# A change to a kernel

A Trainium2 kernel in Tile. Each change is traced through the code before it is run; then its result is given, and at the end why.

## The inputs

From the reference program:

~~~python
D_MODEL = 2048
BATCH = 1
SEQ = 256
DEPTH = 1
MEM_LEN = 256
EPS = 1e-6
NEG_INF = -1e30
D_FF = 5632
MIX_WIDTH = D_MODEL
GLA_WIDTH = MIX_WIDTH // 2
MOBA_WIDTH = MIX_WIDTH - GLA_WIDTH
GLA_HEADS = 4
GLA_DV = GLA_WIDTH // GLA_HEADS
GLA_DK = GLA_DV // 2
GLA_QK = GLA_HEADS * GLA_DK
GLA_GATE_RANK = 16
GLA_GATE_TAU = 16.0
GLA_CHUNK = 64
MOBA_DH = 128
MOBA_HEADS = MOBA_WIDTH // MOBA_DH
MOBA_BLOCK = 256
MOBA_TOPK = 3
MOBA_QCHUNK = 32
XATTN_HEADS = 4
XATTN_DH = 128
XATTN_WIDTH = XATTN_HEADS * XATTN_DH
IN_SPLITS = (GLA_QK, GLA_QK, GLA_WIDTH, GLA_WIDTH, GLA_GATE_RANK, MOBA_WIDTH, MOBA_WIDTH, MOBA_WIDTH)
W_IN_COLS = sum(IN_SPLITS)
kernel_name = "hymba_gla_moba_macaron_layer"
_drawn_inputs = setup_inputs
def setup_inputs(seed: int = 0) -> dict:
    key = jax.random.key(seed)
    ks = jax.random.split(key, 32)
    L = DEPTH
    def w(k, shape, fan_in):
        return jax.random.normal(k, shape, jnp.float32) * (fan_in ** -0.5)
    def gain(k, shape):
        return 1.0 + 0.05 * jax.random.normal(k, shape, jnp.float32)
    return {
        "x": jax.random.normal(ks[0], (BATCH, SEQ, D_MODEL), jnp.float32),
        "mem": jax.random.normal(ks[1], (BATCH, MEM_LEN, D_MODEL), jnp.float32),
        "ffn1_norm": gain(ks[2], (L, D_MODEL)),
        "ffn1_w_gate": w(ks[3], (L, D_MODEL, D_FF), D_MODEL),
        "ffn1_w_up": w(ks[4], (L, D_MODEL, D_FF), D_MODEL),
        "ffn1_w_down": w(ks[5], (L, D_FF, D_MODEL), D_FF),
        "mix_norm": gain(ks[6], (L, D_MODEL)),
        "w_in": w(ks[7], (L, D_MODEL, W_IN_COLS), D_MODEL),
        "gla_w_gate2": w(ks[8], (L, GLA_GATE_RANK, GLA_QK), GLA_GATE_RANK),
        "gla_b_gate2": 0.1 * jax.random.normal(ks[9], (L, GLA_QK), jnp.float32),
        "gla_out_norm": gain(ks[10], (L, GLA_DV)),
        "moba_q_norm": gain(ks[11], (L, MOBA_DH)),
        "moba_k_norm": gain(ks[12], (L, MOBA_DH)),
        "w_out": w(ks[13], (L, MIX_WIDTH, D_MODEL), MIX_WIDTH),
        "xattn_norm": gain(ks[14], (L, D_MODEL)),
        "mem_norm": gain(ks[15], (L, D_MODEL)),
        "xattn_w_q": w(ks[16], (L, D_MODEL, XATTN_WIDTH), D_MODEL),
        "xattn_w_kv": w(ks[17], (L, D_MODEL, 2 * XATTN_WIDTH), D_MODEL),
        "xattn_w_o": w(ks[18], (L, XATTN_WIDTH, D_MODEL), XATTN_WIDTH),
        "xattn_q_norm": gain(ks[19], (L, XATTN_DH)),
        "xattn_k_norm": gain(ks[20], (L, XATTN_DH)),
        "ffn2_norm": gain(ks[21], (L, D_MODEL)),
        "ffn2_w_gate": w(ks[22], (L, D_MODEL, D_FF), D_MODEL),
        "ffn2_w_up": w(ks[23], (L, D_MODEL, D_FF), D_MODEL),
        "ffn2_w_down": w(ks[24], (L, D_FF, D_MODEL), D_FF),
    }
def setup_inputs(seed=0):
    import zlib
    import numpy as np
    out = dict(_drawn_inputs(seed))
    spreads = {}
    factors = {'gla_b_gate2': 3.53,
     'gla_out_norm': 2.865,
     'moba_q_norm': 8.0,
     'moba_k_norm': 8.0,
     'xattn_norm': 8.0,
     'mem_norm': 8.0,
     'xattn_q_norm': 8.0,
     'xattn_k_norm': 8.0,
     'ffn2_norm': 3.029}
    for name, (base, spread) in spreads.items():
        noise = np.random.default_rng([zlib.crc32(name.encode()), seed]).standard_normal(out[name].shape)
        drawn = base * np.exp(spread * noise) if base else spread * noise
        out[name] = __import__('jax').numpy.asarray(drawn.astype(out[name].dtype))
    for name, factor in factors.items():
        out[name] = (out[name] * factor).astype(out[name].dtype)
    return out
~~~

## The kernel

This version passes the check below.

~~~python
import collections
from contextlib import ExitStack, contextmanager
import concourse.bass as bass
import concourse.tile as tile
from concourse import mybir
from concourse.masks import make_identity
from concourse._compat import with_exitstack
F32 = mybir.dt.float32
F32R = mybir.dt.float32r
BF16 = mybir.dt.bfloat16
AF = mybir.ActivationFunctionType
ALU = mybir.AluOpType
AX = mybir.AxisListType
PSUM = bass.MemoryType.PSUM
P = 128
D = 2048
T = 256
M = 256
NT = T // P
KC = D // P
DFF = 5632
NB = 512
EPS = 1e-6
NEG = -1e30
GH = 4
GDK = 128
GDV = 256
GQK = GH * GDK
GW = GH * GDV
RANK = 16
TAU = 16.0
CH = 64
NCH = T // CH
BH = 8
DH = 128
XH = 4
XW = XH * DH
OFF_Q, OFF_K, OFF_V, OFF_R = 0, GQK, 2 * GQK, 2 * GQK + GW
OFF_LR = OFF_R + GW
OFF_MQ = OFF_LR + RANK
OFF_MK = OFF_MQ + BH * DH
OFF_MV = OFF_MK + BH * DH
RAWS = 3
HIS = 6
T2K = 7
KINDS = "NSNSNSNN"
@with_exitstack
def hymba_layer(ctx: ExitStack, tc: tile.TileContext, x, mem, ffn1_norm, ffn1_w_gate, ffn1_w_up,
                ffn1_w_down, mix_norm, w_in, gla_w_gate2, gla_b_gate2, gla_out_norm, moba_q_norm,
                moba_k_norm, w_out, xattn_norm, mem_norm, xattn_w_q, xattn_w_kv, xattn_w_o,
                xattn_q_norm, xattn_k_norm, ffn2_norm, ffn2_w_gate, ffn2_w_up, ffn2_w_down, out):
    nc = tc.nc
    x, mem, out = x[0], mem[0], out[0]
    w1g, w1u, w1d = ffn1_w_gate[0], ffn1_w_up[0], ffn1_w_down[0]
    w2g, w2u, w2d = ffn2_w_gate[0], ffn2_w_up[0], ffn2_w_down[0]
    w_in, w_out = w_in[0], w_out[0]
    w_q, w_kv, w_o = xattn_w_q[0], xattn_w_kv[0], xattn_w_o[0]
    const = ctx.enter_context(tc.tile_pool(name="const", bufs=1))
    wp = ctx.enter_context(tc.tile_pool(name="wp", bufs=RAWS))
    act = ctx.enter_context(tc.tile_pool(name="act", bufs=1))
    small = ctx.enter_context(tc.tile_pool(name="small", bufs=2))
    pools = {}
    @contextmanager
    def phase(name, n_mm):
        with tc.tile_pool(name=f"mm{name}", bufs=n_mm, space=PSUM) as mm, \
                tc.tile_pool(name=f"aux{name}", bufs=8 - n_mm, space=PSUM) as aux, \
                tc.tile_pool(name=f"tmp{name}", bufs=2) as tmp, \
                tc.tile_pool(name=f"own{name}", bufs=1) as own:
            pools.update(mm=mm, aux=aux, tmp=tmp, own=own)
            yield
    count = [0]
    def nm(s):
        count[0] += 1
        return f"{s}_{count[0]}"
    x_sb = act.tile([P, NT, D], F32, tag="x", name="x_sb")
    norms = [ffn1_norm, mix_norm, xattn_norm, mem_norm, ffn2_norm]
    G1, GMIX, GX, GMEM, G2 = range(5)
    graw = const.tile([P, P], F32, name="graw")
    nc.sync.dma_start(graw[:KC, :], ffn1_norm.rearrange("o (c p) -> (o c) p", p=P))
    for t in range(NT):
        nc.sync.dma_start(x_sb[:, t, :NB], x[t * P:(t + 1) * P, :NB])
    warm = small.tile([P, 48], F32, tag="warm", name="warm", bufs=1)[:, :1]
    nc.vector.memset(warm, 0.0)
    nc.scalar.activation(warm, warm, AF.Silu)
    ident = const.tile([P, P], F32, name="ident")
    make_identity(nc, ident)
    gT1 = const.tile([P, 32], F32, name="gT1")[:, :KC]
    gT2 = const.tile([P, 96], F32, name="gT2")[:, :4 * KC + 4]
    gT = [gT1] + [gT2[:, i * KC:(i + 1) * KC] for i in range(4)]
    g_mq, g_mk, g_xq, g_xk = (gT2[:, 4 * KC + i:4 * KC + i + 1] for i in range(4))
    def turn_gains(src, dst, ps):
        n = src.shape[0]
        nc.tensor.transpose(ps[:, :n], src, ident[:n, :n])
        nc.scalar.activation(dst, ps[:, :n], AF.Copy)
    def aux_tile(shape):
        n = 1
        for s in shape[1:]:
            n *= s
        t = pools["aux"].tile([P, NB], F32, tag="aux", name=nm("aux"))[:, :n]
        if len(shape) == 3:
            t = t.rearrange("p (a b) -> p a b", a=shape[1])
        return t
    def act_tile(shape, tag, dtype=F32):
        return act.tile(shape, dtype, tag=tag, name=nm(tag))
    def own_tile(shape, tag, dtype=F32):
        return pools["own"].tile(shape, dtype, tag=tag, name=nm(tag))
    def tmp_tile(shape, tag, bufs=2, dtype=F32):
        return pools["tmp"].tile(shape, dtype, tag=tag, name=nm(tag), bufs=bufs)
    def half_kb(shape=(P, NB)):
        return tmp_tile(list(shape), "t2k", 8 if "mix" in pools else T2K)
    ahead = {}
    def raw_tile():
        return wp.tile([P, 4, NB], F32, tag="raw", name=nm("raw"))
    def load_raw(k0, c0, w, n=NB, step=4):
        raw = raw_tile()[:, :step, :n]
        nc.sync.dma_start(raw, w[k0 * P:(k0 + step) * P, c0:c0 + n].rearrange("(k p) n -> p k n", p=P))
        return raw
    def take_raw(k0, c0, w, n=NB, step=4):
        key = id(w), k0, c0
        return ahead.pop(key) if key in ahead else load_raw(k0, c0, w, n, step)
    def load_pair(k0, c0, wg, wu):
        raw = raw_tile()
        for dst, w in ((raw[:, 1:3, :], wg), (raw[:, 0:4:3, :], wu)):
            nc.sync.dma_start(dst, w[k0 * P:(k0 + 2) * P, c0:c0 + NB].rearrange("(k p) n -> p k n", p=P))
        return raw
    def split_to(hi, lo, src):
        nc.scalar.activation(hi, src, AF.Copy)
        nc.vector.tensor_tensor(lo, src, hi.bitcast(F32), op=ALU.subtract)
    def split_raw(raw):
        k, n = raw.shape[1:]
        bufs = 3 if "mix" in pools else HIS
        hi, lo = (tmp_tile([P, 2, NB], tag, bufs, F32R)[:, :k, :n] for tag in ("whi", "wlo"))
        split_to(hi, lo, raw)
        return [(hi[:, i, :], lo[:, i, :]) for i in range(k)]
    def mm3(p, a, w, start, stop):
        nc.tensor.matmul(p, a[0], w[0], start=start, stop=False)
        nc.tensor.matmul(p, a[0], w[1], start=False, stop=False)
        nc.tensor.matmul(p, a[1], w[0], start=False, stop=stop)
    def bank(n=NB):
        return pools["mm"].tile([P, NB], F32, tag="mm", name=nm("mm"))[:, :n]
    class Block:
        def __init__(self, a, w, c0, nk, done, w_k0=0, n=NB):
            self.a, self.w, self.c0, self.nk, self.w_k0, self.n = a, w, c0, nk, w_k0, n
            self.done = done
            self.ps = [bank(n) for _ in range(NT)]
        def step(self, k0, nk=4):
            hi, lo = self.a
            k2 = k0
            while k2 < k0 + nk:
                raw = take_raw(self.w_k0 + k2, self.c0, self.w, self.n, min(4, k0 + nk - k2))
                for i in range(0, raw.shape[1], 2):
                    ws = split_raw(raw[:, i:i + 2])
                    for t in range(NT):
                        s = slice(t * P, (t + 1) * P)
                        for k, w in enumerate(ws, k2 + i):
                            mm3(self.ps[t], (hi[:, k, s], lo[:, k, s]), w, k == 0,
                                k == self.nk - 1)
                k2 += raw.shape[1]
            pump()
            if k0 + nk == self.nk:
                self.done(self.ps)
    class Pair:
        def __init__(self, a, wg, wu, c0):
            self.a, self.wg, self.wu, self.c0 = a, wg, wu, c0
            self.p = {n: bank() for n in ("p1", "r6", "r7", "p2", "r5", "r3", "q4")}
            self.left = {n: KINDS.count("S") + (0 if n in ("p1", "r6", "r7") else 1) *
                         KINDS.count("N") for n in self.p}
            self.total = dict(self.left)
        def add(self, name, a, w, last):
            first = self.total[name] == self.left[name] and name not in self.begun
            self.begun.add(name)
            mm3(self.p[name], a, w, first, last and self.left[name] == 1)
            if last:
                self.left[name] -= 1
        begun = None
        def step(self, q):
            if self.begun is None:
                self.begun = set()
            a = self.a
            raw = load_pair(2 * q, self.c0, self.wg, self.wu)
            g, u2 = raw[:, 1:3], raw[:, 3:4]
            if KINDS[q] == "N":
                gs, us = split_raw(g), split_raw(raw[:, 0:4:3])
                for name, t, ws in (("p2", 0, gs), ("q4", 1, gs), ("r3", None, us), ("r5", 1, us)):
                    for i, w in enumerate(ws):
                        x = a.diff(2 * q + i) if t is None else a.plain(t, 2 * q + i)
                        self.add(name, x, w, i == 1)
            else:
                sa, sb = (tmp_tile([P, 2, NB], "st") for _ in range(2))
                nc.vector.tensor_tensor(sa, raw[:, 1:4:2], raw[:, 0:1].to_broadcast([P, 2, NB]),
                                        op=ALU.add)
                nc.vector.tensor_tensor(sb[:, 0:1], sa[:, 0:1], u2, op=ALU.add)
                nc.vector.tensor_tensor(sb[:, 1, :], sb[:, 0, :], raw[:, 2, :], op=ALU.add)
                gs, (us,) = split_raw(g), split_raw(u2)
                sums = split_raw(sa) + split_raw(sb)
                e, o = 2 * q, 2 * q + 1
                for name, x, w in (("p1", a.plain(0, e), gs[0]), ("p2", a.plain(0, o), gs[1]),
                                   ("r3", a.comb(3, q), us),
                                   ("r5", a.comb(0, q), sums[0]), ("r7", a.comb(2, q), sums[1]),
                                   ("r6", a.comb(1, q), sums[2]), ("q4", a.plain(1, o), sums[3])):
                    self.add(name, x, w, True)
            pump()
        def early(self):
            self.p1, self.v2, self.v3 = half_kb(), half_kb(), half_kb()
            nc.scalar.activation(self.p1, self.p["p1"], AF.Copy)
            nc.vector.tensor_tensor(self.v2, self.p["r6"], self.p1, op=ALU.subtract)
            nc.vector.tensor_tensor(self.v3, self.p["r7"], self.v2, op=ALU.add)
        def gates(self):
            c = half_kb()
            nc.vector.tensor_tensor(c, self.p["p2"], self.p1, op=ALU.add)
            yield c
            c = half_kb()
            nc.vector.tensor_tensor(c, self.p["q4"], self.v3, op=ALU.subtract)
            yield c
        def ups(self):
            c = self.v2
            nc.vector.tensor_tensor(c, self.p["r3"], c, op=ALU.add)
            nc.vector.tensor_tensor(c, self.p["r5"], c, op=ALU.add)
            yield c
            c = self.v3
            nc.vector.tensor_tensor(c, self.p["r5"], c, op=ALU.add)
            yield c
    behind = collections.deque()
    def pump():
        while behind:
            try:
                next(behind[0])
                return
            except StopIteration:
                behind.popleft()
    def drain():
        while behind:
            pump()
    def run_blocks(specs, late=False, gap=4):
        specs = list(specs)
        if late:
            pair = [Block(*sp) for sp in specs[:2]]
            for b in pair:
                for k in range(0, b.nk - gap, gap):
                    b.step(k, gap)
            drain()
            for b in pair:
                b.step(b.nk - gap, gap)
            specs = specs[2:]
        for sp in specs:
            b = Block(*sp)
            for k in range(0, b.nk, 4):
                b.step(k)
    def rsqrt_of(ss, n, tag):
        shape = list(ss.shape)
        v = small.tile(shape, F32, tag="v", name=nm("v"))
        r = small.tile(shape, F32, tag=tag + "r", name=nm("r"))
        q = small.tile(shape, F32, tag="q", name=nm("q"))
        nc.vector.tensor_scalar(v, ss, 1.0 / n, EPS, op0=ALU.mult, op1=ALU.add)
        nc.scalar.activation(r, v, AF.Sqrt)
        nc.vector.reciprocal(r, r)
        nc.vector.tensor_tensor(q, r, r, op=ALU.mult)
        nc.vector.tensor_tensor(q, q, v, op=ALU.mult)
        nc.vector.tensor_scalar(q, q, -0.5, 1.5, op0=ALU.mult, op1=ALU.add)
        nc.vector.tensor_tensor(r, r, q, op=ALU.mult)
        return r
    def sumsq(src, dst):
        junk = tmp_tile([P, NB], "junk", 1, BF16)
        n = src.shape[-1]
        nc.scalar.activation(junk[:, :n], src, AF.Square, accum_out=dst)
    def norm_block(c, j, t, gi, hi, lo, ss, pt=None):
        pt = aux_tile([P, 4, P]) if pt is None else pt.rearrange("p (a b) -> p a b", a=4)
        for i in range(4):
            nc.tensor.transpose(pt[:, i, :], c[:, i * P:(i + 1) * P], ident)
        xg = tmp_tile([P, 4, P], "xg", 2 if "mix" in pools else 3)
        g = gT[gi][:, 4 * j:4 * j + 4]
        nc.vector.tensor_tensor(xg, pt, g[:, :, None].to_broadcast([P, 4, P]), op=ALU.mult)
        s = (slice(None), slice(4 * j, 4 * j + 4), slice(t * P, (t + 1) * P))
        split_to(hi[s], lo[s], xg)
        sumsq(c, ss[:, t, j:j + 1])
        return xg
    def finish_norm(ss):
        tot = small.tile([P, NT], F32, tag="sst", name=nm("sst"))
        nc.vector.tensor_reduce(tot, ss, axis=AX.X, op=ALU.add)
        return rsqrt_of(tot, D, "n")
    class Normed:
        def __init__(self, gi, pairs=False):
            self.gi, self.pairs, self.hi = gi, pairs, None
        def begin(self):
            self.hi, self.lo = (act_tile([P, KC, T], tag, F32R) for tag in ("xhi", "xlo"))
            self.ss = small.tile([P, NT, 4], F32, tag="ss", name=nm("ss"))
            if self.pairs:
                self.s = [q for q in range(KC // 2) if KINDS[q] == "S"]
                self.n = [q for q in range(KC // 2) if KINDS[q] == "N"]
                self.e = [own_tile([P, len(self.s), 4, P], t, F32R) for t in ("eh", "el")]
                self.d = [own_tile([P, len(self.n), 2, P], t, F32R) for t in ("dh", "dl")]
        def block(self, j, spare=(None, None)):
            if self.hi is None:
                self.begin()
            x = [norm_block(x_sb[:, t, j * NB:(j + 1) * NB], j, t, self.gi, self.hi, self.lo,
                            self.ss, spare[t]) for t in range(NT)]
            if self.pairs:
                for q in (2 * j, 2 * j + 1):
                    self.sums(q, [y[:, 2 * q - 4 * j:2 * q - 4 * j + 2, :] for y in x])
            if j == 3:
                self.rstd = finish_norm(self.ss)
        def sums(self, q, x):
            f = tmp_tile([P, 4, P], "xg", 3)
            if KINDS[q] == "S":
                for out, x0, x1 in ((f[:, 0], x[1][:, 0], x[1][:, 1]),
                                    (f[:, 1], x[0][:, 0], f[:, 0]),
                                    (f[:, 2], x[1][:, 0], x[0][:, 0]),
                                    (f[:, 3], x[0][:, 1], f[:, 1])):
                    nc.vector.tensor_tensor(out, x0, x1, op=ALU.subtract)
                i = self.s.index(q)
                split_to(self.e[0][:, i], self.e[1][:, i], f)
            else:
                f = f[:, :2]
                nc.vector.tensor_tensor(f, x[0], x[1], op=ALU.subtract)
                i = self.n.index(q)
                split_to(self.d[0][:, i], self.d[1][:, i], f)
        def plain(self, t, k):
            s = slice(t * P, (t + 1) * P)
            return self.hi[:, k, s], self.lo[:, k, s]
        def comb(self, c, q):
            return tuple(e[:, self.s.index(q), c] for e in self.e)
        def diff(self, k):
            return tuple(d[:, self.n.index(k // 2), k % 2] for d in self.d)
        def behind(self, j):
            self.block(j)
            yield
        def __iter__(self):
            return iter((self.hi, self.lo))
    def ffn(a, wg, wu, wd, after):
        for b0, b1 in ((0, 4), (4, 8), (8, 11)):
            nk = 4 * (b1 - b0)
            hh = act_tile([P, KC, T], "bighi", F32R)
            hl = act_tile([P, KC, T], "biglo", F32R)
            def turn(b, h):
                for t in range(NT):
                    pt = aux_tile([P, 4, P])
                    for i in range(4):
                        nc.tensor.transpose(pt[:, i, :], h[t][:, i * P:(i + 1) * P], ident)
                    s = (slice(None), slice(4 * (b - b0), 4 * (b - b0) + 4),
                         slice(t * P, (t + 1) * P))
                    split_to(hh[s], hl[s], pt)
                    if t == 0:
                        yield
                yield
            sg = {}
            def gate_done(ps):
                for t in range(NT):
                    sg[t] = half_kb()
                    nc.scalar.activation(sg[t], ps[t], AF.Silu, scale=a.rstd[:, t:t + 1])
            def up_done(ps):
                h = [half_kb() for _ in range(NT)]
                for t in range(NT):
                    nc.vector.scalar_tensor_tensor(h[t], ps[t], a.rstd[:, t:t + 1], sg[t],
                                                   op0=ALU.mult, op1=ALU.mult)
                behind.append(turn(0, h))
            if b0 == 0:
                run_blocks([(a, wg, 0, KC, gate_done), (a, wu, 0, KC, up_done)], late=True)
            for b in range(max(b0, 1), b1):
                pair = Pair(a, wg, wu, b * NB)
                for q in range(KC // 2):
                    pair.step(q)
                    if q == KINDS.rindex("S"):
                        pair.early()
                h = []
                for t, (g, u) in enumerate(zip(list(pair.gates()), list(pair.ups()))):
                    r = a.rstd[:, t:t + 1]
                    nc.scalar.activation(g, g, AF.Silu, scale=r)
                    nc.vector.scalar_tensor_tensor(u, u, r, g, op0=ALU.mult, op1=ALU.mult)
                    h.append(u)
                behind.append(turn(b, h))
            def down_done(j):
                def f(ps):
                    for t in range(NT):
                        c = x_sb[:, t, j * NB:(j + 1) * NB]
                        nc.vector.scalar_tensor_tensor(c, ps[t], 0.5, c, op0=ALU.mult, op1=ALU.add)
                        if b1 == 11:
                            after(j, t)
                return f
            run_blocks([((hh, hl), wd, j * NB, nk, down_done(j), 4 * b0) for j in range(4)],
                       late=True)
    phases = [phase("a", 7)]
    phases[0].__enter__()
    def next_phase(name, n_mm):
        phases.pop().__exit__(None, None, None)
        phases.append(phase(name, n_mm))
        phases[0].__enter__()
    turn_gains(graw[:KC, :], gT1, bank())
    n1 = Normed(G1, True)
    def load_x(j):
        nc.sync.dma_start(x_sb[:, :, j * NB:(j + 1) * NB],
                          x[:, j * NB:(j + 1) * NB].rearrange("(t p) n -> p t n", p=P))
    def start():
        for j in range(1, 4):
            n1.block(j)
            yield
    def load_st(k0):
        raw = ahead[id(w1g), k0, 0] = tmp_tile([P, 2, NB], "st")
        nc.sync.dma_start(raw, w1g[k0 * P:(k0 + 2) * P, :NB].rearrange("(k p) n -> p k n", p=P))
    load_st(0)
    load_x(1)
    load_st(2)
    load_x(2)
    ahead[id(w1g), 4, 0] = load_raw(4, 0, w1g)
    load_x(3)
    ahead[id(w1g), 8, 0] = load_raw(8, 0, w1g)
    n1.block(0, (bank(), bank()))
    behind.append(start())
    pump()
    graw2 = half_kb()[:4 * KC + 4, :P]
    for i, g in enumerate(norms[1:]):
        nc.gpsimd.dma_start(graw2[i * KC:(i + 1) * KC, :], g.rearrange("o (c p) -> (o c) p", p=P))
    for i, g in enumerate((moba_q_norm, moba_k_norm, xattn_q_norm, xattn_k_norm)):
        nc.gpsimd.dma_start(graw2[4 * KC + i:4 * KC + i + 1, :], g)
    def other_gains():
        turn_gains(graw2, gT2, aux_tile([P, NB]))
        yield
    behind.append(other_gains())
    n2 = Normed(GMIX)
    def after1(j, t):
        if t == NT - 1:
            behind.append(n2.behind(j))
    ffn(n1, w1g, w1u, w1d, after1)
    next_phase("b", 4)
    pools["mix"] = True
    m_cum = pools["own"].tile([P, P], F32R, name="m_cum")
    m_tail = pools["own"].tile([P, P], F32R, name="m_tail")
    m_ch = pools["own"].tile([P, P], F32R, name="m_ch")[:, :2]
    mask = tmp_tile([P, P], "at", 4)
    nc.gpsimd.memset(mask, 1.0 / TAU)
    nc.gpsimd.affine_select(out=mask, in_=mask, compare_op=ALU.is_ge, fill=0.0, base=0,
                            pattern=[[1, P]], channel_multiplier=-1)
    nc.gpsimd.memset(mask[:CH, CH:], 0.0)
    nc.gpsimd.tensor_copy(m_cum, mask)
    mask = tmp_tile([P, P], "at", 4)
    nc.gpsimd.memset(mask, 1.0 / TAU)
    nc.gpsimd.affine_select(out=mask, in_=mask, compare_op=ALU.is_gt, fill=0.0, base=0,
                            pattern=[[-1, P]], channel_multiplier=1)
    nc.gpsimd.memset(mask[CH:, :CH], 0.0)
    nc.gpsimd.tensor_copy(m_tail, mask)
    mask = tmp_tile([P, P], "at", 4)[:, :2]
    nc.gpsimd.memset(mask, 0.0)
    nc.gpsimd.memset(mask[:CH, 0:1], 1.0 / TAU)
    nc.gpsimd.memset(mask[CH:, 1:2], 1.0 / TAU)
    nc.gpsimd.tensor_copy(m_ch, mask)
    early = own_tile([P, BH, T], "s8d")
    bg = early[:, 0:2].rearrange("p a b -> p (a b)")
    nc.sync.dma_start(bg, gla_b_gate2.to_broadcast([P, GQK]))
    go = pools["own"].tile([P, GDV], F32, name="go")
    nc.sync.dma_start(go, gla_out_norm.to_broadcast([P, GDV]))
    wg2 = early[:RANK, 2:4].rearrange("p a b -> p (a b)")
    nc.sync.dma_start(wg2, gla_w_gate2[0])
    oh = act_tile([P, KC, T], "bighi", F32R)
    ol = act_tile([P, KC, T], "biglo", F32R)
    v_sb = own_tile([P, NT, GW], "s8a")
    rg = own_tile([P, NT, GW], "s8b")
    qkT = own_tile([P, 2, GH, T], "s8c")
    ktail = own_tile([P, NT, GQK], "s4a")
    decay = own_tile([P, GH, P // GH], "decay")[:, :, :NCH]
    E = {}
    def scaled(dst, ps, rstd):
        for t in range(NT):
            nc.scalar.activation(dst(t), ps[t], AF.Copy, scale=rstd[:, t:t + 1])
    def v_done(j):
        return lambda ps: scaled(lambda t: v_sb[:, t, j * NB:(j + 1) * NB], ps, n2.rstd)
    R_CUTS = (0, 344, 688, GW)
    def r_done(j):
        c0, c1 = R_CUTS[j], R_CUTS[j + 1]
        def f(ps):
            if j == 2:
                lr = tmp_tile([P, NT, RANK], "S", 6)
                for t in range(NT):
                    nc.vector.tensor_scalar(lr[:, t, :], ps[t][:, c1 - c0:], n2.rstd[:, t:t + 1],
                                            None, op0=ALU.mult)
                behind.append(gates(lr))
            for t in range(NT):
                nc.scalar.activation(rg[:, t, c0:c1], ps[t][:, :c1 - c0], AF.Silu,
                                     scale=n2.rstd[:, t:t + 1])
                if j == 1:
                    c = rg[:, t, :].rearrange("p (h n) -> p h n", h=GH)
                    nc.gpsimd.tensor_tensor(c, c, go[:, None, :].to_broadcast([P, GH, GDV]),
                                            op=ALU.mult)
        return f
    def gates(lr):
        lrT = tmp_tile([RANK, NT, P], "S", 6)
        la = [tmp_tile([P, GQK], "t2k", 8, F32R) for _ in range(NT)]
        ll = own_tile([P, NT, GQK], "s4b", F32R)
        pt = aux_tile([P, NT, P])
        for t in range(NT):
            nc.tensor.transpose(pt[:RANK, t, :], lr[:, t, :], ident)
        nc.vector.tensor_copy(lrT, pt[:RANK])
        yield
        z = [tmp_tile([P, GQK], "xg") for _ in range(NT)]
        e = ktail
        for t in range(NT):
            pz = aux_tile([P, GQK])
            nc.tensor.matmul(pz, lrT[:, t, :], wg2, start=True, stop=True)
            nc.vector.tensor_tensor(z[t], pz, bg, op=ALU.add)
            nc.vector.scalar_tensor_tensor(e[:, t, :], z[t], -1.0, z[t], op0=ALU.mult, op1=ALU.min)
        yield
        nc.scalar.activation(e, e, AF.Exp)
        nc.scalar.activation(e, e, AF.Ln, bias=1.0)
        yield
        for t in range(NT):
            nc.vector.scalar_tensor_tensor(z[t], z[t], 0.0, e[:, t, :], op0=ALU.min,
                                           op1=ALU.subtract)
            split_to(la[t], ll[:, t, :], z[t])
        yield
        for t in range(NT):
            pb = aux_tile([P, GQK])
            nc.tensor.matmul(pb, m_cum, la[t], start=True, stop=False)
            nc.tensor.matmul(pb, m_cum, ll[:, t, :], start=False, stop=True)
            E["q", t] = half_kb()
            E["k", t] = half_kb()
            E["t", t] = half_kb()
            nc.scalar.activation(E["q", t], pb, AF.Exp)
            nc.scalar.activation(E["k", t], pb, AF.Exp, scale=-1.0)
            pb = aux_tile([P, GQK])
            nc.tensor.matmul(pb, m_tail, la[t], start=True, stop=False)
            nc.tensor.matmul(pb, m_tail, ll[:, t, :], start=False, stop=True)
            nc.scalar.activation(E["t", t], pb, AF.Exp)
            yield
        pd = aux_tile([P, GH, NCH])
        for h in range(GH):
            for t in range(NT):
                for i, src in enumerate((la[t], ll[:, t, :])):
                    nc.tensor.matmul(pd[:, h, 2 * t:2 * t + 2], src[:, h * GDK:(h + 1) * GDK],
                                     m_ch, start=i == 0, stop=i == 1)
        nc.scalar.activation(decay, pd, AF.Exp)
        yield
    def turn4(src, dst):
        for t in range(NT):
            pt = aux_tile([P, 4, P])
            for i in range(4):
                nc.tensor.transpose(pt[:, i, :], src[t][:, i * P:(i + 1) * P], ident)
            nc.vector.tensor_copy(dst[:, :, t * P:(t + 1) * P], pt)
        yield
    def q_done(ps):
        qd = [tmp_tile([P, GQK], "xg") for _ in range(NT)]
        rq = small.tile([P, NT], F32, tag="rq", name=nm("rq"))
        nc.vector.tensor_scalar(rq, n2.rstd, GDK ** -0.5, None, op0=ALU.mult)
        for t in range(NT):
            nc.vector.scalar_tensor_tensor(qd[t], ps[t], rq[:, t:t + 1], E["q", t], op0=ALU.mult,
                                           op1=ALU.mult)
        behind.append(turn4(qd, qkT[:, 0]))
    def k_done(ps):
        ki = [tmp_tile([P, GQK], "xg") for _ in range(NT)]
        for t in range(NT):
            r = n2.rstd[:, t:t + 1]
            nc.vector.scalar_tensor_tensor(ki[t], ps[t], r, E["k", t], op0=ALU.mult, op1=ALU.mult)
            nc.vector.scalar_tensor_tensor(ktail[:, t, :], ps[t], r, E["t", t], op0=ALU.mult,
                                           op1=ALU.mult)
        behind.append(turn4(ki, qkT[:, 1]))
        behind.append(gla())
    def gla():
        S, at, o = {}, {}, {}
        def first(h):
            for c in range(NCH - 1):
                t, r = divmod(c, 2)
                rows = slice(r * CH, (r + 1) * CH)
                pu = aux_tile([P, GDV])
                nc.tensor.matmul(pu, ktail[rows, t, h * GDK:(h + 1) * GDK],
                                 v_sb[rows, t, h * GDV:(h + 1) * GDV], start=True, stop=True)
                S[h, c + 1] = tmp_tile([P, GDV], "S", 6)
                if c == 0:
                    nc.vector.tensor_copy(S[h, 1], pu)
                else:
                    nc.vector.scalar_tensor_tensor(S[h, c + 1], S[h, c], decay[:, h, c:c + 1], pu,
                                                   op0=ALU.mult, op1=ALU.add)
            for t in range(NT):
                s = slice(t * P, (t + 1) * P)
                pa = aux_tile([P, P])
                nc.tensor.matmul(pa, qkT[:, 1, h, s], qkT[:, 0, h, s], start=True, stop=True)
                a = at[h, t] = tmp_tile([P, P], "at", 4)
                nc.gpsimd.memset(a[:CH, CH:], 0.0)
                nc.gpsimd.memset(a[CH:, :CH], 0.0)
                nc.scalar.activation(a[:CH, :CH], pa[:CH, :CH], AF.Copy)
                nc.scalar.activation(a[CH:, CH:], pa[CH:, CH:], AF.Copy)
                nc.gpsimd.affine_select(out=a, in_=a, compare_op=ALU.is_ge, fill=0.0, base=0,
                                        pattern=[[1, P]], channel_multiplier=-1)
        def second(h):
            po = aux_tile([P, NT, GDV])
            ss = small.tile([P, NT], F32, tag="gss", name=nm("gss"))
            for t in range(NT):
                nc.tensor.matmul(po[:, t, :], at[h, t], v_sb[:, t, h * GDV:(h + 1) * GDV],
                                 start=t == 0, stop=False, skip_group_check=True)
                for r in range(2):
                    c = 2 * t + r
                    if c:
                        nc.tensor.matmul(po[r * CH:(r + 1) * CH, t, :],
                                         qkT[:, 0, h, c * CH:(c + 1) * CH], S[h, c],
                                         start=False, stop=c == NCH - 1, skip_group_check=True)
            for t in range(NT):
                sumsq(po[:, t, :], ss[:, t:t + 1])
            ro = rsqrt_of(ss, GDV, "o")
            for t in range(NT):
                o[h, t] = tmp_tile([P, GDV], "o", 3)
                nc.vector.scalar_tensor_tensor(o[h, t], po[:, t, :], ro[:, t:t + 1],
                                               rg[:, t, h * GDV:(h + 1) * GDV],
                                               op0=ALU.mult, op1=ALU.mult)
        def third(h):
            pt = aux_tile([P, 2, T])
            for i in range(2):
                for t in range(NT):
                    nc.tensor.transpose(pt[:, i, t * P:(t + 1) * P],
                                        o[h, t][:, i * P:(i + 1) * P], ident)
            split_to(oh[:, 2 * h:2 * h + 2, :], ol[:, 2 * h:2 * h + 2, :], pt)
        for i in range(GH + 2):
            if i < GH:
                first(i)
                yield
            if 0 <= i - 2 < GH:
                third(i - 2)
                yield
            if 0 <= i - 1 < GH:
                second(i - 1)
                yield
    def head_norm(ps, rstd, gain, dst, then=None):
        qs = [half_kb() for _ in range(NT)]
        scaled(lambda t: qs[t], ps, rstd)
        for t in range(NT):
            sq = tmp_tile([P, NB], "xg")
            nc.scalar.activation(sq, qs[t], AF.Square)
            ss = small.tile([P, 4], F32, tag="hss", name=nm("hss"))
            nc.vector.tensor_reduce(ss, sq.rearrange("p (h n) -> p h n", h=4), axis=AX.X,
                                    op=ALU.add)
            r = rsqrt_of(ss, DH, "h")
            q3 = qs[t].rearrange("p (h n) -> p h n", h=4)
            nc.vector.tensor_tensor(q3, q3, r[:, :, None].to_broadcast([P, 4, DH]), op=ALU.mult)
        def turn():
            yield
            for t in range(NT):
                pt = aux_tile([P, 4, P])
                for i in range(4):
                    nc.tensor.transpose(pt[:, i, :], qs[t][:, i * P:(i + 1) * P], ident)
                nc.vector.tensor_scalar(dst[:, :, t * P:(t + 1) * P], pt, gain, None, op0=ALU.mult)
            yield
        behind.append(turn())
        if then is not None:
            behind.append(then)
    def softmax_rows(p, segs):
        sums = small.tile([P, 2], F32, tag="sums", name=nm("sums"))
        for i, s in enumerate(segs):
            m = small.tile([P, 1], F32, tag="mx", name=nm("mx"))
            nc.vector.tensor_reduce(m, p[:, s], axis=AX.X, op=ALU.max, negate=True)
            nc.scalar.activation(p[:, s], p[:, s], AF.Exp, bias=m, accum_out=sums[:, i:i + 1])
        nc.vector.reciprocal(sums, sums)
        for i, s in enumerate(segs):
            nc.vector.tensor_scalar(p[:, s], p[:, s], sums[:, i:i + 1], None, op0=ALU.mult)
    mixer = {}
    def moba_scores(heads):
        pT = mixer["pT"]
        p = {}
        def turn(h):
            pt = aux_tile([P, 3, P])
            for i in range(3):
                nc.tensor.transpose(pt[:, i, :], p[h][:, i, :], ident)
            nc.vector.tensor_copy(pT[:, h % 5], pt)
        for h in heads:
            psx = aux_tile([P, 3 * P])
            nc.tensor.matmul(psx[:, :P], mixer["mqT"][:, h, :P], mixer["mkT"][:, h, :P], start=True,
                             stop=True)
            nc.tensor.matmul(psx[:, P:], mixer["mqT"][:, h, P:], mixer["mkT"][:, h, :], start=True,
                             stop=True)
            p[h] = half_kb((P, 4, P))
            pf = p[h].rearrange("p a b -> p (a b)")
            nc.scalar.activation(pf[:, :3 * P], psx, AF.Copy, scale=DH ** -0.5)
            diag = p[h].rearrange("p (a b) n -> p a b n", a=2)[:, :, 0, :]
            nc.gpsimd.affine_select(out=diag, in_=diag, compare_op=ALU.is_ge, fill=NEG, base=0,
                                    pattern=[[0, 2], [-1, P]], channel_multiplier=1)
            softmax_rows(pf, (slice(0, P), slice(P, 3 * P)))
            if h - 1 in p:
                turn(h - 1)
            yield
        turn(heads[-1])
        yield
    def moba_out(heads):
        mv, pT = mixer["mv"], mixer["pT"]
        for h in heads:
            po = aux_tile([P, T])
            nc.tensor.matmul(po, mv[:, 0, h * DH:(h + 1) * DH], pT[:, h % 5, 0:2, :], start=True,
                             stop=False, skip_group_check=True)
            nc.tensor.matmul(po[:, P:], mv[:, 1, h * DH:(h + 1) * DH], pT[:, h % 5, 2, :],
                             start=False, stop=True, skip_group_check=True)
            split_to(oh[:, 8 + h, :], ol[:, 8 + h, :], po)
    def moba_second():
        it = moba_scores(range(4, 8))
        for h in range(4):
            moba_out([h])
            next(it)
            yield
        yield from it
    def mq_done(j):
        def f(ps):
            if j == 0:
                mixer["mqT"] = own_tile([P, BH, T], "s8d")
            head_norm(ps, n2.rstd, g_mq, mixer["mqT"][:, 4 * j:4 * j + 4, :])
        return f
    def mk_done(j):
        def f(ps):
            if j == 0:
                drain()
                mixer["mkT"] = own_tile([P, BH, T], "s8c")
                mixer["pT"] = own_tile([P, 5, 3, P], "s8b")
            head_norm(ps, n2.rstd, g_mk, mixer["mkT"][:, 4 * j:4 * j + 4, :],
                      moba_scores(range(4)) if j == 0 else None)
        return f
    def mv_done(j):
        def f(ps):
            if j == 0:
                drain()
                mixer["mv"] = own_tile([P, NT, BH * DH], "s8a")
            scaled(lambda t: mixer["mv"][:, t, j * NB:(j + 1) * NB], ps, n2.rstd)
            if j == 0:
                behind.append(moba_second())
        return f
    def in_block(off, done, n=NB):
        return (n2, w_in, off, KC, done, 0, n)
    def r_block(j):
        n = R_CUTS[j + 1] - R_CUTS[j] + (RANK if j == 2 else 0)
        return in_block(OFF_R + R_CUTS[j], r_done(j), n)
    run_blocks([r_block(2), in_block(OFF_V, v_done(0)), in_block(OFF_V + NB, v_done(1)),
                r_block(0), r_block(1), in_block(OFF_Q, q_done), in_block(OFF_K, k_done),
                in_block(OFF_MQ, mq_done(0)), in_block(OFF_MQ + NB, mq_done(1)),
                in_block(OFF_MK, mk_done(0)), in_block(OFF_MK + NB, mk_done(1)),
                in_block(OFF_MV, mv_done(0)), in_block(OFF_MV + NB, mv_done(1))], late=True)
    class Halves:
        def __init__(self, tags):
            self.parts = [own_tile([P, 8, M], t, F32R) for t in tags]
        def __getitem__(self, i):
            p, k, s = i
            if isinstance(k, slice):
                return self.parts[k.start // 8][p, k.start % 8:k.start % 8 + k.stop - k.start, s]
            return self.parts[k // 8][p, k % 8, s]
    memory = {}
    def moba_last():
        for h in (4, 6):
            moba_out([h, h + 1])
            yield
    def mem_norm_steps():
        def load(j):
            mb = [half_kb() for _ in range(NT)]
            for t in range(NT):
                nc.sync.dma_start(mb[t], mem[t * P:(t + 1) * P, j * NB:(j + 1) * NB])
            return mb
        mb = load(0)
        yield
        am = memory["a"] = Halves(("s8b", "s8c")), Halves(("s8d", "s8a"))
        ss = small.tile([P, NT, 4], F32, tag="ssm", name=nm("ss"))
        for j in range(4):
            nxt = load(j + 1) if j < 3 else None
            for t in range(NT):
                norm_block(mb[t], j, t, GMEM, *am, ss)
            mb = nxt
            yield
        memory["rstd"] = finish_norm(ss)
    n3 = Normed(GX)
    def add_done(n, j, more=None):
        def f(ps):
            for t in range(NT):
                c = x_sb[:, t, j * NB:(j + 1) * NB]
                nc.vector.tensor_tensor(c, ps[t], c, op=ALU.add)
            behind.append(n.behind(j))
            if more is not None:
                behind.append(more())
        return f
    drain()
    behind.append(moba_last())
    run_blocks([((oh, ol), w_out, j * NB, KC, add_done(n3, j, mem_norm_steps if j == 1 else None))
                for j in range(4)], late=True)
    drain()
    am = memory["a"]
    xqT = own_tile([P, XH, T], "s4a")
    xkT = own_tile([P, XH, M], "s4b")
    xpv = act_tile([P, 6, 2, T], "bighi")
    xv = xpv[:, 4:].rearrange("p a b c -> p a (b c)")
    xo = act_tile([P, 2, XH, T], "biglo", F32R)
    xo_h, xo_l = xo[:, 0], xo[:, 1]
    def read_scores():
        p = {}
        def turn(h):
            pt = aux_tile([P, 2, T])
            for t in range(NT):
                for k in range(2):
                    nc.tensor.transpose(pt[:, k, t * P:(t + 1) * P], p[h][:, 2 * t + k, :], ident)
            nc.vector.tensor_copy(xpv[:, h], pt)
        for h in range(XH):
            psx = aux_tile([P, NT, M])
            for t in range(NT):
                nc.tensor.matmul(psx[:, t, :], xqT[:, h, t * P:(t + 1) * P], xkT[:, h, :],
                                 start=True, stop=True)
            p[h] = half_kb((P, 4, P))
            pf = p[h].rearrange("p a b -> p (a b)")
            nc.scalar.activation(pf, psx.rearrange("p a b -> p (a b)"), AF.Copy, scale=DH ** -0.5)
            softmax_rows(pf, (slice(0, M), slice(M, 2 * M)))
            if h:
                turn(h - 1)
            yield
        turn(XH - 1)
        yield
    def read_out(heads):
        for h in heads:
            po = aux_tile([P, T])
            for k in range(2):
                nc.tensor.matmul(po, xv[:, k, h * DH:(h + 1) * DH], xpv[:, h, k, :], start=k == 0,
                                 stop=k == 1)
            split_to(xo_h[:, h, :], xo_l[:, h, :], po)
        yield
    def xv_done(j):
        def f(ps):
            scaled(lambda t: xv[:, t, j * 2 * DH:(j + 1) * 2 * DH], ps, memory["rstd"])
            behind.append(read_out((2 * j, 2 * j + 1)))
        return f
    run_blocks([(am, w_kv, 0, KC, lambda ps: head_norm(ps, memory["rstd"], g_xk, xkT)),
                (n3, w_q, 0, KC, lambda ps: head_norm(ps, n3.rstd, g_xq, xqT, read_scores())),
                (am, w_kv, XW, KC, xv_done(0), 0, 2 * DH),
                (am, w_kv, XW + 2 * DH, KC, xv_done(1), 0, 2 * DH)])
    next_phase("c", 7)
    del pools["mix"]
    n4 = Normed(G2, True)
    run_blocks([((xo_h, xo_l), w_o, j * NB, XH, add_done(n4, j)) for j in range(4)], late=True,
               gap=2)
    def after2(j, t):
        nc.sync.dma_start(out[t * P:(t + 1) * P, j * NB:(j + 1) * NB],
                          x_sb[:, t, j * NB:(j + 1) * NB])
    ffn(n4, w2g, w2u, w2d, after2)
    phases.pop().__exit__(None, None, None)
_INS = ["x", "mem", "ffn1_norm", "ffn1_w_gate", "ffn1_w_up", "ffn1_w_down", "mix_norm", "w_in",
        "gla_w_gate2", "gla_b_gate2", "gla_out_norm", "moba_q_norm", "moba_k_norm", "w_out",
        "xattn_norm", "mem_norm", "xattn_w_q", "xattn_w_kv", "xattn_w_o", "xattn_q_norm",
        "xattn_k_norm", "ffn2_norm", "ffn2_w_gate", "ffn2_w_up", "ffn2_w_down"]
_OUTS = [((1, 256, 2048), "float32")]
def kernel(**inputs):
    import numpy as _np
    import concourse.bacc as _bacc
    import concourse.tile as _tile
    from concourse import mybir as _mybir
    from concourse.bass_utils import run_bass_kernel_spmd as _run
    nc = _bacc.Bacc("TRN2", target_bir_lowering=False, num_devices=1)
    arrays, args = {}, []
    for name in _INS:
        a = _np.ascontiguousarray(inputs[name])
        arrays[f"in_{name}_dram"] = a
        args.append(nc.dram_tensor(f"in_{name}_dram", a.shape, _mybir.dt.from_np(a.dtype), kind="ExternalInput").ap())
    for i, (shape, dtype) in enumerate(_OUTS):
        dt = _mybir.dt.from_np(_np.dtype(dtype))
        args.append(nc.dram_tensor(f"out_{i}_dram", shape, dt, kind="ExternalOutput").ap())
    with _tile.TileContext(nc) as tc:
        hymba_layer(tc, *args)
    r = _run(nc, [arrays], core_ids=[0])
    got = tuple(r.results[0][f"out_{i}_dram"] for i in range(len(_OUTS)))
    return got[0]
~~~

## The check

Each version is built for the chip and then run in the instruction-level simulator with its race detector on. The run must end, and the outputs must be finite and agree with the reference within bounds. A version can fail by a data race, a semaphore race, a deadlock, NaN or inf, wrong values, a read of memory that it has not written, or a refusal by the build. The simulator fills memory that was never written with NaN and refuses most reads of bytes that still belong to an earlier tile. Tile gives a tile its slot at its first write; tiles of one tag take their slots in the order in which the code first writes them, while other ready work may be reordered; a deadlock over slots is found when the kernel is built.

## Change 1, to the kernel above

~~~diff
--- before.py
+++ after.py
@@ -123,9 +123,10 @@
         for dst, w in ((raw[:, 1:3, :], wg), (raw[:, 0:4:3, :], wu)):
             nc.sync.dma_start(dst, w[k0 * P:(k0 + 2) * P, c0:c0 + NB].rearrange("(k p) n -> p k n", p=P))
         return raw
+    last, first = [], []
     def split_to(hi, lo, src):
-        nc.scalar.activation(hi, src, AF.Copy)
-        nc.vector.tensor_tensor(lo, src, hi.bitcast(F32), op=ALU.subtract)
+        return (nc.scalar.activation(hi, src, AF.Copy),
+                nc.vector.tensor_tensor(lo, src, hi.bitcast(F32), op=ALU.subtract))
     def split_raw(raw):
         k, n = raw.shape[1:]
         bufs = 3 if "mix" in pools else HIS
@@ -144,6 +145,11 @@
             self.done = done
             self.ps = [bank(n) for _ in range(NT)]
         def step(self, k0, nk=4):
+            with ExitStack() as stack:
+                while first:
+                    stack.enter_context(tc.issue_after(first.pop()))
+                self.products(k0, nk)
+        def products(self, k0, nk):
             hi, lo = self.a
             k2 = k0
             while k2 < k0 + nk:
@@ -271,7 +277,7 @@
         g = gT[gi][:, 4 * j:4 * j + 4]
         nc.vector.tensor_tensor(xg, pt, g[:, :, None].to_broadcast([P, 4, P]), op=ALU.mult)
         s = (slice(None), slice(4 * j, 4 * j + 4), slice(t * P, (t + 1) * P))
-        split_to(hi[s], lo[s], xg)
+        last[:] = [i.ins for i in split_to(hi[s], lo[s], xg)]
         sumsq(c, ss[:, t, j:j + 1])
         return xg
     def finish_norm(ss):
@@ -294,11 +300,13 @@
                 self.begin()
             x = [norm_block(x_sb[:, t, j * NB:(j + 1) * NB], j, t, self.gi, self.hi, self.lo,
                             self.ss, spare[t]) for t in range(NT)]
+            if j == 3:
+                self.rstd = finish_norm(self.ss)
+            return x
+        def all_sums(self, j, x):
             if self.pairs:
                 for q in (2 * j, 2 * j + 1):
                     self.sums(q, [y[:, 2 * q - 4 * j:2 * q - 4 * j + 2, :] for y in x])
-            if j == 3:
-                self.rstd = finish_norm(self.ss)
         def sums(self, q, x):
             f = tmp_tile([P, 4, P], "xg", 3)
             if KINDS[q] == "S":
@@ -322,7 +330,7 @@
         def diff(self, k):
             return tuple(d[:, self.n.index(k // 2), k % 2] for d in self.d)
         def behind(self, j):
-            self.block(j)
+            self.all_sums(j, self.block(j))
             yield
         def __iter__(self):
             return iter((self.hi, self.lo))
@@ -384,15 +392,17 @@
         phases.pop().__exit__(None, None, None)
         phases.append(phase(name, n_mm))
         phases[0].__enter__()
-    turn_gains(graw[:KC, :], gT1, bank())
     n1 = Normed(G1, True)
     def load_x(j):
         nc.sync.dma_start(x_sb[:, :, j * NB:(j + 1) * NB],
                           x[:, j * NB:(j + 1) * NB].rearrange("(t p) n -> p t n", p=P))
     def start():
+        y = x0
         for j in range(1, 4):
-            n1.block(j)
-            yield
+            n1.all_sums(j - 1, y)
+            y = n1.block(j)
+            yield
+        n1.all_sums(3, y)
     def load_st(k0):
         raw = ahead[id(w1g), k0, 0] = tmp_tile([P, 2, NB], "st")
         nc.sync.dma_start(raw, w1g[k0 * P:(k0 + 2) * P, :NB].rearrange("(k p) n -> p k n", p=P))
@@ -403,9 +413,11 @@
     ahead[id(w1g), 4, 0] = load_raw(4, 0, w1g)
     load_x(3)
     ahead[id(w1g), 8, 0] = load_raw(8, 0, w1g)
-    n1.block(0, (bank(), bank()))
+    with tc.manual_schedule(engines={nc.scalar.engine, nc.vector.engine}):
+        turn_gains(graw[:KC, :], gT1, bank())
+        x0 = n1.block(0, (bank(), bank()))
+    first.extend(last)
     behind.append(start())
-    pump()
     graw2 = half_kb()[:4 * KC + 4, :P]
     for i, g in enumerate(norms[1:]):
         nc.gpsimd.dma_start(graw2[i * KC:(i + 1) * KC, :], g.rearrange("o (c p) -> (o c) p", p=P))
~~~

### Trace

1. The diff in order.
- `last, first = [], []` are two Python lists in `hymba_layer`. `split_to` now returns its two instructions.
- `Block.step` becomes a wrapper that enters `tc.issue_after` for each entry of `first`, then calls `products`, which is the old body with `pump()` and `done`.
- `norm_block` stores `.ins` of its ScalarE and VectorE split instructions in `last`.
- `Normed.block` loses the sums, which move to `all_sums`. `finish_norm` comes before them and `x` is returned. This touches tag "xg" (3 slots), `e`/`d` (own eh, el, dh, dl) and small tags.
- `Normed.behind` calls both.
- `turn_gains(graw...)` moves below the x and weight loads: one mm bank, `gT1`.
- `start` shifts each block's sums one trip later.
- The opening work sits in `tc.manual_schedule` over ScalarE and VectorE. `first` receives `last`, and the early `pump()` goes.

2. Names. Does another `first` or `last` capture the new ones? `Pair.add` has a parameter `last` and a local `first`; `gla` defines its own `first(h)`. `Block.step` resolves `first` to the list of `hymba_layer`, which no later statement at that level rebinds. `last[:] =` mutates and does not bind a local. `x0` in `start` is a closure read at the first `next`, after `x0 = n1.block(...)`. The loop's `x0` in `sums` is local. All names resolve.

3. Without the early pump, are hi/lo columns written before the products that read them? With `late=True`, the gate Block steps k = 0, 4, 8.
- Step 0 reads chunks 0..3, written by `n1.block(0)`. Its pump emits `all_sums(0, x0)` and block 1.
- Step 4 reads chunks 4..7, written by block 1. Its pump emits the sums of 1 and block 2.
- Step 8 reads chunks 8..11, from block 2. Its pump emits the sums of 2 and block 3.
- The up Block's step 0 pumps `all_sums(3, y)`; `start` ends with StopIteration, and the same pump goes on to `other_gains`.
- Step 4 finishes that generator, `drain()` finds nothing left, and both k = 12 steps read chunks 12..15 from block 3.

Each write precedes its read in program order, so Tile tracks it as an ordinary dependency.

4. `rstd` and the sums. `gate_done` reads `a.rstd` at k = 12, after block 3 has set it. The first `Pair` comes after both Blocks, and `comb`/`diff` read e/d for q = 0..7. Sums 0,1 are in the first pump, 2,3 in the second, 4,5 in the third, 6,7 in the fourth. None is missing. In the second FFN, `n4.behind(j)` calls block then sums, and the late `run_blocks` of `w_o` leaves the last generator in `behind`. The next `run_blocks` in `ffn` starts with step(0), whose pump runs it, before the k = 12 chunks and before `rstd` is used. It is the same queue as before, with `finish_norm` merely ahead of the sums; it reads only `ss`, complete after four blocks.

5. Slots of "xg". Could holding x across a step starve the three slots? The order of first writes is x(0,t0), x(0,t1), f(q0), f(q1), x(1,t0), x(1,t1), f(q2), f(q3) and so on, exactly the old order. The two x tiles take two slots and f(q0) the third; f(q1) waits for f(q0)'s splits, which depend on neither f(q1) nor a later tile. Block 1's x tiles wait for sums 0 to finish reading. The products between them take whi, wlo and raw but no "xg". For block 3, x is held over the up Block's step 0 and then read. No circular wait forms. Is x ever read after its slot is reassigned? A release depends on all accessors, the delayed sums included.

6. PSUM. `turn_gains` takes one mm bank, block 0 takes two spare ones, and the two first Blocks take four: 1 + 2 + 4 = 7 = `n_mm`. The later blocks use the single aux bank, for one transpose group at a time, each read by the xg multiply. This order is unchanged. `turn_gains` still precedes `norm_block`'s read of `gT1`, and `ident` was made earlier, so moving it leaves no unwritten read.

7. The manual schedule. Inside it, ScalarE runs in code order: the gT1 copy, then for each t a hi copy and a Square. VectorE runs xg multiply, then lo subtract, twice. Their inputs are TensorE transposes of `graw` and `x_sb[:, t, :NB]`, and both DMAs are emitted earlier. Does an in-order constraint meet a producer that sits later? For t=0, multiply, copy, subtract, Square are each fed by something earlier. `junk` has one slot: the second Square waits for the first, ahead on the same engine. The TensorE transposes for t=1 write another bank and wait on none of these. No cycle follows.

8. `issue_after`. `first` holds the ScalarE copy and VectorE subtract of t = 1. Popping enters both contexts, and `products` runs inside the `with`, so instructions on each engine in step 0 and in its pump go behind the matching one. Every edge runs from an earlier instruction to a later one. Can a slot wait run back? The held splits need xg's second slot, `xhi`/`xlo`, a spare bank and DMA data; none is freed by step 0's `whi`/`wlo` work. The list is empty afterwards, so later steps add no edges. NoSync edges only add order and remove no semaphore, so Tile still generates the waits for real dependencies.

9. The preloaded weights: `ahead` keeps keys 0 and 2 in the two "st" slots and 4 and 8 in raw slots. `take_raw` with shape 2 gives k2 = 0, 2, 4 in step 0, as before. Holding back their splits only delays the release, and the held splits do not need "st" or raw. `graw2` takes one t2k slot, is read in `other_gains` before `gate_done` asks for two, and is then freed.

10. Operands: no new shape, dtype or engine use appears, and arithmetic is unchanged. The forms `.ins`, `.engine` and `manual_schedule` are builder interfaces whose definitions are not printed; the printed lines show nothing against them.

11. Weighing. The riskiest new access is the delayed read of x's "xg" tiles in `all_sums` after a whole step. The unchanged order of first writes and `all_sums(j - 1, y)` standing before `n1.block(j)` close it. The ordering edges all point forward. The forecast is a pass, with leftover doubt on the builder's handling of the manual region.

Verdict before the run: it passes the check (chance of passing: 87 in 100).

### Result

The version passed the check.

## Why change 1 passed

A near version deadlocked:

~~~text
DeadlockException: Deadlock detected!
Tile aux_42_252 (needed by I-253, InstMatmult from kernel.py::275) is waiting for a slot of tag 'aux' of pool 'auxa' (bufs=1); all of that tag's slots are held by aux_33_198.
Tile xg_34_203 (needed by I-204, InstTensorTensor from kernel.py::278) is waiting for a slot of tag 'xg' of pool 'tmpa' (bufs=3); all of that tag's slots are held by xg_15_123, xg_17_133, xg_31_192.
Tile whi_80_443 (needed by I-445, InstActivation from kernel.py::128) is waiting for a slot of tag 'whi' of pool 'tmpa' (bufs=6); all of that tag's slots are held by whi_38_220, whi_40_236, whi_50_285, whi_52_301, whi_75_409, whi_77_425.
[cut]
~~~

From that version to this one:

~~~diff
--- before.py
+++ after.py
@@ -400,6 +400,6 @@
         y = x0
         for j in range(1, 4):
-            y, z = n1.block(j), y
-            n1.all_sums(j - 1, z)
+            n1.all_sums(j - 1, y)
+            y = n1.block(j)
             yield
         n1.all_sums(3, y)
~~~

The rule comes from the preamble and the code: tiles of one tag take slots in the order of their first writes, and "xg" in `norm_block` and `sums` has three.

The weak place is `start`, because x now outlives its own block. In this version `n1.all_sums(j - 1, y)` stands before `y = n1.block(j)`. The two old x tiles hold two slots, and the `f` tiles of both sums pass one after another through the third. Once those sums have read x, the slots free and block j's two tiles follow.

The near version evaluates `n1.block(j)` first. Its message fits: `xg_34_203`, needed by an InstTensorTensor, the `xg` multiply, waits while `xg_15_123`, `xg_17_133` and `xg_31_192` hold all three slots. These are likely block 0's two tiles and block 1's first. Block 0's tiles are released only after `all_sums(0, z)`, whose `f` tiles come after `xg_34_203` in the tag's order. That closes the cycle.

`aux_33_198` is likely the transpose bank that the stuck multiply should read, so `aux_42_252` waits behind it. The `whi` line is likely a consequence too. With only the order swapped, the build finds no cycle and the check passes.

On a chip. No chip run of this version is shown, and a pass in the simulator leaves that open.

The trace in hindsight. The forecast was right. Step 5 decided it: it listed the first writes of "xg", placed x(0,t0), x(0,t1) and f(q0) in the three slots, and showed that f(q1) needs only f(q0)'s splits. Step 11 named the same access and the order that closes it.

Recounted: the pumps at gate steps 0, 4 and 8 and up step 0 emit sums 0 to 3; the mm banks are 1 + 2 + 4 = 7; `first` holds the two t = 1 splits.

Step 10 rested on builder interfaces that are not printed. The pass settles that `manual_schedule`, `.ins` and `issue_after` build and run here; it does not settle how they behave elsewhere.

To carry over. When a change makes a tile outlive its block so that its consumer runs later, list the tag's first writes in code order and check that the consumer, with any tile of that tag it allocates, comes before the next block's tiles once the slots are full.
